# A change to a kernel

A Trainium2 kernel in Tile for eight cores. Each change is traced through the code before it is run; then its result is given, and at the end why.

## The inputs

From the reference program:

~~~python
D_MODEL = 1024
BATCH = 1
SEQ = 1024
DEPTH = 1
CTX_LEN = 256
GRID_W = 64
D_RNN = 1024
N_LRU_BLOCKS = 16
LRU_BLOCK = D_RNN // N_LRU_BLOCKS
CONV_W = 4
LRU_C = 8.0
N_HEADS = 16
HEAD_DIM = 64
D_NA = N_HEADS * HEAD_DIM
WIN_R = 8
WIN_C = 16
QBLK_C = 16
KBLK_C = 32
ROPE_BASE = 10000.0
N_EXPERTS = 16
D_EXPERT = 2048
EC_CAPACITY = 2
IN_SIZES = (D_RNN, D_RNN, D_NA, D_NA, D_NA, D_MODEL, D_MODEL)
N_IN = sum(IN_SIZES)
EPS = 1e-6
NEG_INF = -1e30
kernel_name = 'hybrid_rglru_natten_ecmoe_dit_layer'
_drawn_inputs = setup_float32
def setup_float32(seed: int = 0) -> dict:
    key = jax.random.key(0)
    ks = jax.random.split(key, 24)
    f32 = jnp.float32
    def nrm(k, shape, fan_in):
        return jax.random.normal(k, shape, f32) * (fan_in ** -0.5)
    def small(k, shape):
        return 0.02 * jax.random.normal(k, shape, f32)
    u = jax.random.uniform(ks[14], (DEPTH, 2, D_RNN), f32, minval=0.9, maxval=0.999)
    p = u ** (1.0 / LRU_C)
    lam = jnp.log(p) - jnp.log1p(-p)
    return {
        'x': jax.random.normal(ks[0], (BATCH, SEQ, D_MODEL), f32),
        'c': jax.random.normal(ks[1], (BATCH, D_MODEL), f32),
        'ctx': jax.random.normal(ks[2], (BATCH, CTX_LEN, D_MODEL), f32),
        'c_ctx': jax.random.normal(ks[3], (D_MODEL,), f32),
        'w_mod': nrm(ks[4], (DEPTH, D_MODEL, 6 * D_MODEL), D_MODEL),
        'b_mod': small(ks[5], (DEPTH, 6 * D_MODEL)),
        'w_in': nrm(ks[6], (DEPTH, D_MODEL, N_IN), D_MODEL),
        'b_in': small(ks[7], (DEPTH, N_IN)),
        'conv_w': nrm(ks[8], (DEPTH, CONV_W, D_RNN), CONV_W),
        'conv_b': small(ks[9], (DEPTH, D_RNN)),
        'lru_wa': nrm(ks[10], (DEPTH, 2, N_LRU_BLOCKS, LRU_BLOCK, LRU_BLOCK), LRU_BLOCK),
        'lru_ba': small(ks[11], (DEPTH, 2, D_RNN)),
        'lru_wi': nrm(ks[12], (DEPTH, 2, N_LRU_BLOCKS, LRU_BLOCK, LRU_BLOCK), LRU_BLOCK),
        'lru_bi': small(ks[13], (DEPTH, 2, D_RNN)),
        'lru_lambda': lam,
        'na_rpb': 0.1 * jax.random.normal(ks[15], (DEPTH, N_HEADS, 2 * WIN_R - 1, 2 * WIN_C - 1), f32),
        'w_proj_rnn': nrm(ks[16], (DEPTH, D_RNN, D_MODEL), D_RNN),
        'w_proj_na': nrm(ks[17], (DEPTH, D_NA, D_MODEL), D_NA),
        'w_out': nrm(ks[18], (DEPTH, D_MODEL, D_MODEL), D_MODEL),
        'w_router': nrm(ks[19], (DEPTH, D_MODEL, N_EXPERTS), D_MODEL),
        'w_exp_gate': nrm(ks[20], (DEPTH, N_EXPERTS, D_MODEL, D_EXPERT), D_MODEL),
        'w_exp_up': nrm(ks[21], (DEPTH, N_EXPERTS, D_MODEL, D_EXPERT), D_MODEL),
        'w_exp_down': nrm(ks[22], (DEPTH, N_EXPERTS, D_EXPERT, D_MODEL), D_EXPERT),
        'final_norm': 1.0 + small(ks[23], (D_MODEL,)),
    }
def setup_float32(seed=0):
    import zlib
    import numpy as np
    out = dict(_drawn_inputs(seed))
    spreads = {}
    factors = {'lru_ba': 22.211, 'lru_bi': 8.0, 'na_rpb': 23.407, 'final_norm': 8.725}
    for name, (base, spread) in spreads.items():
        noise = np.random.default_rng([zlib.crc32(name.encode()), seed]).standard_normal(out[name].shape)
        drawn = base * np.exp(spread * noise) if base else spread * noise
        out[name] = __import__('jax').numpy.asarray(drawn.astype(out[name].dtype))
    for name, factor in factors.items():
        out[name] = (out[name] * factor).astype(out[name].dtype)
    return out
def setup_inputs():
    return {k: jnp.asarray(v).astype(jnp.bfloat16) for k, v in setup_float32(0).items()}
~~~

## The kernel

This version passes the check below. Parts that the changes do not touch are left out, as marked.

~~~python
from contextlib import ExitStack
import ml_dtypes
import numpy as np
import concourse.bass as bass
from concourse import mybir
from concourse.libnrt import PhysicalAddress, get_dma_mask_from_physical, logical_to_physical_core_id
from concourse.kernels.custom_comms.mesh import (
    tile_mesh_allgather_device,
    tile_mesh_alltoall_device,
    tile_mesh_reducescatter_device,
)
F32 = mybir.dt.float32
BF16 = mybir.dt.bfloat16
AF = mybir.ActivationFunctionType
ALU = mybir.AluOpType
AX = mybir.AxisListType
GROUPS = [list(range(8))]
KS = (0, 8, 24, 32)
TY = (0, 1, 1, 2)
ALL3 = ("core_a", "core_b", "hbm")
def input_shard_spec():
    return {
# ... lines 23 to 36 left out
    ident = np.eye(128, dtype=np.float32)
# ... lines 38 to 75 left out
def kernel(tc, ins, outs):
    nc = tc.nc
    V, S, G, T, SP = nc.vector, nc.scalar, nc.gpsimd, nc.tensor, nc.sync
    pid = nc.partition_id()
# ... lines 80 to 85 left out
    rpb_d = nc.dram_tensor("rpb_pad", [1, 1088], BF16)
    tw_d = nc.dram_tensor("tw_scr", [16, 3 * 38 * 32], BF16)
    xg_d = nc.dram_tensor("xg_scr", [1024, 1024], BF16)
    def mms(out_ap, pairs):
        n = len(pairs)
        for i, (l, r) in enumerate(pairs):
            T.matmul(out_ap, lhsT=l, rhs=r, start=(i == 0), stop=(i == n - 1))
# ... lines 93 to 97 left out
    ):
        def psS(name="psS"):
            return PS.tile([128, 2, 512], F32, name=name, tag="S", bufs=2)
        def psM(shape, dt=F32, name="psM"):
            return PS.tile(shape, dt, name=name, tag="mm", bufs=3)
        def ps1(shape, dt=F32, name="ps1"):
            return PS.tile(shape, dt, name=name, tag="sm", bufs=1)
        def flat(ap):
            return ap.rearrange("p a b -> p (a b)")
        cnt = [0]
        def at(kb, shape, dt=BF16, name="t", bufs=None):
            cnt[0] += 1
            kw = {} if bufs is None else {"bufs": bufs, "tag": name}
            nm = f"{name}_{cnt[0]}" if bufs is None else name
            return M.tile(shape, dt, name=nm, offset=int(kb * 1024), **kw)
        SLOTS = [8 * i for i in range(8)] + [98 + 8 * i for i in range(5)] + [64 + 8 * i for i in range(4)]
        def warm(n):
            pw_ = ps1([128, 384], name="warm")
            for _ in range(n):
                T.matmul(pw_[:], lhsT=ident, rhs=cst[:], start=True, stop=True)
        def slot(i):
            return at(SLOTS[i], [128, 8, 512], name="w")
        cst = K.tile([128, 384], BF16, name="cst")
        ident = cst[:, 0:128]
        rotm = cst[:, 128:256]
        tri = cst[:, 256:384]
        prm = K.tile([128, 24], F32, name="prm")
        prm2 = K.tile([128, 6], F32, name="prm2")
        mod1 = K.tile([128, 8, 4], F32, name="mod1")
        mod2 = K.tile([128, 8, 4], F32, name="mod2")
        yrT = K.tile([128, 8, 128], BF16, name="yrT")
        ynT = K.tile([128, 8, 128], BF16, name="ynT")
        sgT = K.tile([128, 8, 256], BF16, name="sgT")
        wrt = K.tile([128, 8, 16], BF16, name="wrt")
        ones = K.tile([128, 128], BF16, name="ones")
        V.memset(ones[:], 1.0)
        if True:
            prmb = K.tile([128, 24], BF16, name="prmb")
            prmm = K.tile([128, 6], BF16, name="prmm")
            ccb = K.tile([128, 8, 2], BF16, name="ccb")
            win = at(84, [128, 8, 7, 128], name="win")
            JC = {0: (0, 0), 2: (0, 1), 4: (0, 2), 6: (0, 3), 7: (0, 4), 1: (1, 0), 3: (1, 1), 5: (1, 2)}
            xTg = at(64, [128, 8, 8, 128], name="xTg")
            xTo = at(124, [128, 8, 128], name="xTo")
            cTt = [at(80 + 2.5 * q_, [128, 5 - 2 * q_, 256], name="cT") for q_ in range(2)]
            def xT(j, c0, n):
                return xTg[:, c0 // 128:(c0 + n) // 128, j, :]
            def cT(j, c0, n):
                return cTt[JC[j][0]][:, JC[j][1], c0:c0 + n]
            xraw = [at(98 + 2 * i, [128, 1024], name="xraw") for i in range(10)]
# ... lines 148 to 166 left out
            epst = K.tile([128, 1], F32, name="epst")
            V.memset(epst[:], 1e-6)
            def xload(i):
                src = ins["x"][0, i * 128:(i + 1) * 128, :] if i < 8 else ins["ctx"][0, (i - 8) * 128:(i - 7) * 128, :]
                SP.dma_start(out=xraw[i][:], in_=src)
# ... lines 172 to 178 left out
            def wload(s):
                SP.dma_start(out=win[:, :, s, :], in_=winv[:, :, s, bass.ds(pid * 128, 128)])
# ... lines 181 to 191 left out
            cth = K.tile([128, 16], F32, name="cth")
            ccf = ccb[:].rearrange("p j v -> p (j v)")
            S.activation(out=cth[:], in_=ccf, func=AF.Tanh, scale=0.5)
            sqd = K.tile([128, 1], F32, name="sqd")
            S.activation(out=sqd[:], in_=epst[:], func=AF.Sqrt)
            V.scalar_tensor_tensor(out=cth[:], in0=cth[:], scalar=1.0, in1=ccf, op0=ALU.add, op1=ALU.mult)
            cs = K.tile([128, 8, 2], BF16, name="cs")
# ... lines 199 to 201 left out
            ss = K.tile([128, 10], F32, name="ss")
            rs = K.tile([128, 10], F32, name="rs")
            sd = K.tile([128, 10], F32, name="sd")
            def stat(src, i, eng):
                junk = at(118 + 2 * (i % 2), [128, 1024], name=f"junk{i % 2}", bufs=1)
                if eng is S:
                    S.activation(out=junk[:], in_=src[:], func=AF.Square, accum_out=ss[:, i:i + 1])
                else:
                    V.tensor_tensor_reduce(
                        out=junk[:], in0=src[:], in1=src[:], scale=1.0, scalar=0.0,
                        op0=ALU.mult, op1=ALU.add, accum_out=ss[:, i:i + 1],
                    )
            pm = ps1([128, 4], name="pm")
            mine1 = K.tile([128, 4], F32, name="mine1")
# ... lines 216 to 231 left out
            JJ = {0: 0, 2: 0, 4: 0, 6: 0, 7: 0, 1: 1, 3: 1, 5: 1}
            def mod_ev(dst, src, j, v):
                if JJ[j] == 0:
                    V.tensor_scalar(out=dst, in0=src, scalar1=mod1[:, j, 2 + v:3 + v], scalar2=mod1[:, j, v:v + 1], op0=ALU.mult, op1=ALU.add)
                else:
                    S.activation(out=dst, in_=src, func=AF.Identity, scale=mod1[:, j, 2 + v:3 + v], bias=mod1[:, j, v:v + 1])
# ... lines 238 to 268 left out
            def wtloads(tok):
                for nm in ("w_proj_rnn", "w_proj_na", "w_out"):
                    for hh in range(2):
                        wt[nm, hh] = slot(len(wt))
                        G.tensor_copy(out=wt[nm, hh][0:1, 0, 0:1], in_=tok)
                        SP.dma_start(out=wt[nm, hh][:], in_=ins[nm][0].rearrange("(j p) n -> p j n", p=128)[:, :, 512 * hh:512 * hh + 512])
                SP.dma_start(out=wrt[:], in_=ins["w_router"][0].rearrange("(j p) e -> p j e", p=128))
                loadc(0, 2)
            echunks = {}
            def eload(key, t_):
                e, part, a, b = key
                if part == "d":
                    src = ins["w_exp_down"][0, e].rearrange("(k p) d -> p k d", p=128)[:, 8 * b:8 * b + 8, 512 * a:512 * a + 512]
                else:
                    nm = "w_exp_gate" if part == "g" else "w_exp_up"
                    src = ins[nm][0, e].rearrange("(j p) f -> p j f", p=128)[:, :, 512 * a:512 * a + 512]
                SP.dma_start(out=t_[:], in_=src)
                echunks[key] = t_
# ... lines 287 to 292 left out
            CSLOT = [6, 7] + list(range(8, 17)) + list(range(0, 6)) + [6, 7] + list(range(8, 13))
            def loadc(lo, hi, tok=None):
                for n in range(lo, hi):
                    t_ = slot(CSLOT[n])
                    if tok is not None:
                        G.tensor_copy(out=t_[0:1, 0, 0:1], in_=tok)
                    eload(order[n], t_)
# ... lines 300 to 313 left out
            warm(8)
            def zmm(ps_ap, s, src, c0, n):
                o = ps_ap.rearrange("p (a b) -> p a b", b=128) if src is xT else ps_ap
                mms(o, [(win[:, j, s, :], src(j, c0, n)) for j in range(8)])
            hb = K.tile([128, 4], F32, name="hb")
            sp4 = K.tile([128, 2], F32, name="sp4")
            nsp4 = K.tile([128, 2], F32, name="nsp4")
            bq = K.tile([128, 1], F32, name="bq")
# ... lines 322 to 341 left out
            hbg = K.tile([128, 2], F32, name="hbg")
            V.tensor_scalar(out=hbg[:], in0=prm[:, 5:7], scalar1=0.5, scalar2=None, op0=ALU.mult)
            yrnn = at(193, [128, 8, 128], name="yrnn")
            gts = {}
            def zev(s, src, c0, n, dst, scale=None, bias_=None, act=False):
                p = psM([128, n], name="pz")
                zmm(p[:], s, src, c0, n)
                if s == 1 or act:
                    kw = {} if scale is None else {"scale": scale}
                    S.activation(out=dst, in_=p[:], func=AF.Identity, bias=prm[:, s:s + 1] if bias_ is None else bias_, **kw)
                elif scale is None:
                    V.tensor_scalar(out=dst, in0=p[:], scalar1=prm[:, s:s + 1], scalar2=None, op0=ALU.add)
                else:
                    V.tensor_scalar(out=dst, in0=p[:], scalar1=prm[:, s:s + 1], scalar2=scale, op0=ALU.add, op1=ALU.mult)
            def qk_a(which, c):
                nat = at(167, [128, 512], name="nat", bufs=2)
                if which == 0:
                    zev(2, xT, 512 * c, 512, nat[:], 0.125, bq[:], act=True)
                else:
                    zev(3, xT, 512 * c, 512, nat[:])
                return nat
# ... lines 363 to 379 left out
            def conv(src, s0, d0, n):
                p = psM([128, n], name="pconv")
                mms(p[:], [(dg[:, k, :], src[:, s0 + k:s0 + k + n]) for k in range(4)])
                V.tensor_scalar(out=xc[:, d0:d0 + n], in0=p[:], scalar1=prm[:, 11:12], scalar2=None, op0=ALU.add)
            def lgate(gi, d):
                g_ = at((110, 105)[gi], [128, 1280], F32 if gi == 0 else BF16, name=f"gt{gi}", bufs=2)
                p = psS("pgate")
                p2 = psM([128, 256], name="pgate2")
                for c in range(2):
                    T.matmul(p[:, c, :], lhsT=lw[:, gi * 2 + d, :], rhs=xc[:, 256 * d + 512 * c:256 * d + 512 * c + 512], start=True, stop=True)
                T.matmul(p2[:], lhsT=lw[:, gi * 2 + d, :], rhs=xc[:, 256 * d + 1024:256 * d + 1280], start=True, stop=True)
                S.activation(out=g_[:, 0:1024], in_=flat(p[:]), func=AF.Tanh, scale=0.5, bias=hb[:, gi * 2 + d:gi * 2 + d + 1])
                S.activation(out=g_[:, 1024:1280], in_=p2[:], func=AF.Tanh, scale=0.5, bias=hb[:, gi * 2 + d:gi * 2 + d + 1])
                gts[d, gi] = g_
            def coef(d):
                a_ = at(120, [128, 1280], F32, name="a_", bufs=2)
                th = at(130, [128, 1280], name="th", bufs=2)
                S.activation(out=a_[:], in_=gts[d, 0][:], func=AF.Exp, scale=nsp4[:, d:d + 1], bias=nsp4[:, d:d + 1])
                S.activation(out=th[:], in_=gts[d, 0][:], func=AF.Tanh, scale=sp4[:, d:d + 1], bias=sp4[:, d:d + 1])
                G.tensor_tensor(out=gts[d, 0][:], in0=a_[:], in1=a_[:], op=ALU.mult)
                gts[d, 2], gts[d, 3] = a_, th
            def igate(d):
                V.scalar_tensor_tensor(out=gts[d, 1][:], in0=gts[d, 1][:], scalar=1.0, in1=xc[:, 256 * d:256 * d + 1280], op0=ALU.add, op1=ALU.mult)
# ... lines 403 to 412 left out
            def maskadd(half, tys=(0, 1, 2)):
                for ty in tys:
                    (G if half == 0 else V).tensor_tensor(
                        out=bias[:, half, ty * 2:ty * 2 + 2, :], in0=bias[:, half, ty * 2:ty * 2 + 2, :],
                        in1=maskt[:, half, ty:ty + 1, :].broadcast_to([128, 2, 384]), op=ALU.add,
                    )
# ... lines 419 to 421 left out
            mine2 = K.tile([128, 4], F32, name="mine2")
            pm2 = ps1([128, 4], name="pm2")
            for q_, s in enumerate((2, 3, 4, 5)):
                mms(pm2[:, q_:q_ + 1], [(wmB[:, j, s - 2, :], cs[:, j, 0:1]) for j in range(8)])
            V.tensor_tensor(out=mine2[:], in0=pm2[:], in1=prm2[:, 2:6], op=ALU.add)
            V.tensor_scalar(out=mine2[:, 2:3], in0=mine2[:, 2:3], scalar1=1.0, scalar2=None, op0=ALU.add)
            tile_mesh_allgather_device(tc, mod2[:], mine2[:], "R p f -> S p R f", replica_groups=GROUPS)
            wtloads(mine2[0:1, 0:1])
            qk_b(1, 0, natk0)
# ... lines 431 to 445 left out
            V.scalar_tensor_tensor(out=gts[1, 3][:], in0=gts[1, 0][:], scalar=1.0, in1=gts[1, 3][:], op0=ALU.add, op1=ALU.mult)
            S.activation(out=gts[0, 3][:], in_=gts[0, 3][:], func=AF.Sqrt, scale=0.25, bias=0.0)
            zev(4, xT, 0, 512, vT[:, 0:512], act=True)
            zev(4, xT, 512, 512, vT[:, 512:1024], act=True)
            qk_b(0, 1, natq1)
            S.activation(out=gts[1, 3][:], in_=gts[1, 3][:], func=AF.Sqrt, scale=0.25, bias=0.0)
            zev(4, cT, 0, 256, vcT[:])
            V.tensor_tensor(out=gts[0, 3][:], in0=gts[0, 3][:], in1=gts[0, 1][:], op=ALU.mult)
# ... lines 454 to 463 left out
            for c in range(2):
                zmm(p[:, c, :], 0, xT, 512 * c, 512)
            S.activation(out=ygl[:], in_=flat(p[:]), func=AF.Gelu_apprx_tanh, bias=prm[:, 0:1])
            def scan(d, lo=0, hi=1280):
                a_, th, o = gts[d, 2], gts[d, 3], gts[d, 0]
                if d == 0:
                    sl_, ini = slice(lo, hi), o[:, lo - 1:lo]
                else:
                    sl_ = slice(1279 - lo, None if hi == 1280 else 1279 - hi, -1)
                    ini = o[:, 1280 - lo:1281 - lo] if lo else None
                V.tensor_tensor_scan(out=o[:, sl_], data0=a_[:, sl_], data1=th[:, sl_], initial=ini if lo else 0.0, op0=ALU.mult, op1=ALU.add)
            scan(0)
            V.tensor_tensor(out=gts[1, 3][:], in0=gts[1, 3][:], in1=gts[1, 1][:], op=ALU.mult)
            vb = at(153, [128, 4, 4, 128], name="vb")
            vcb = at(157, [128, 2, 128], name="vcb")
            pt = psM([128, 2, 128], BF16, name="ptc")
            for b in range(2):
                T.transpose(pt[:, b, :], vcT[:, 128 * b:128 * b + 128], ident)
            S.copy(out=vcb[:], in_=pt[:])
            for rb in range(4):
                pt = psM([128, 4, 128], BF16, name="ptv")
                for j in range(4):
                    T.transpose(pt[:, j, :], vw[:, j, 128 * rb:128 * rb + 128], ident)
                if rb % 2 == 0:
                    S.copy(out=vb[:, rb], in_=pt[:])
                else:
                    V.tensor_copy(out=vb[:, rb], in_=pt[:])
            gq = []
# ... lines 492 to 495 left out
            def gate_step(n):
                for _ in range(n):
                    if not gq:
                        return
                    gi, c, j = gq.pop(0)
                    if j == 0:
# ... lines 502 to 504 left out
                    if j == 7:
                        tg = at(166, [128, 512], name="tg", bufs=1)
                        S.activation(out=tg[:], in_=p[:], func=AF.Tanh, scale=0.5, bias=hbg[:, gi:gi + 1])
                        G.tensor_scalar(
                            out=sg[:, 4 * c:4 * c + 4, 128 * gi:128 * gi + 128], in0=tg[:].rearrange("p (a b) -> p a b", b=128),
                            scalar1=0.5, scalar2=0.5, op0=ALU.mult, op1=ALU.add,
                        )
            def yrnn_out():
                hs = gts[0, 2]
                G.tensor_tensor(out=hs[:, 0:1024], in0=gts[0, 0][:, 256:1280], in1=gts[1, 0][:, 0:1024], op=ALU.add)
                G.tensor_tensor(out=flat(yrnn[:]), in0=hs[:, 0:1024], in1=ygl[:], op=ALU.mult)
                tile_mesh_alltoall_device(tc, yrT[:], yrnn[:], replica_groups=GROUPS)
            st = {}
            def stA(it):
# ... lines 519 to 525 left out
                T.matmul(sc[:, 1, 0:64], lhsT=qv, rhs=kv[:, 10:12, :], start=True, stop=False)
                T.matmul(sc[:, 0, 0:320], lhsT=ident, rhs=bt[:, 0:320], start=False, stop=True)
                T.matmul(sc[:, 1, 0:64], lhsT=ident, rhs=bt[:, 320:384], start=False, stop=True)
                nm = K.tile([128, 1], F32, name="nm", tag="nm", bufs=4)
                V.tensor_reduce(out=nm[:], in_=sc[:, :, 0:320], axis=AX.XY, op=ALU.max, negate=True)
                st[it] = [sc, nm, None]
            def stE(it):
                sc, nm, _ = st[it]
                P = at(158, [128, 640], name="P", bufs=3)
                sm = K.tile([128, 1], F32, name="sm", tag="sm", bufs=4)
                S.activation(out=P[:].rearrange("p (a b) -> p a b", a=2), in_=sc[:, :, 0:320], func=AF.Exp, bias=nm[:], accum_out=sm[:])
                st[it] = [P, sm, None]
            def stB(it):
                P, sm, _ = st[it]
                pt = psM([128, 640], BF16, name="ptp")
                for b in range(5):
                    T.transpose(pt[:, 128 * b:128 * b + 128], P[:, 128 * b:128 * b + 128], ident)
                PT = at(161.75, [128, 640], name="PT", bufs=3)
                if it % 4 == 0 or (it >= 7 and it % 2 == 0):
                    V.tensor_copy(out=PT[:], in_=pt[:])
                else:
                    S.copy(out=PT[:], in_=pt[:])
                st[it][2] = PT
            def stC(it):
                half, j, h = it // 8, (it // 2) % 4, it % 2
                _, sm, PT = st[it]
                ri = K.tile([128, 1], F32, name="ri", tag="ri", bufs=4)
# ... lines 553 to 555 left out
                osb = st["osb", it // 2]
                po = psM([128, 64], name="po")
                pr = []
                for b in range(5):
                    vv = vb[:, half + b, j, 64 * h:64 * h + 64] if b < 3 else vcb[:, b - 3, 64 * h:64 * h + 64]
                    pr.append((PT[:, 128 * b:128 * b + 128], vv))
                mms(po[:], pr)
                V.tensor_scalar(out=osb[:, 64 * h:64 * h + 64], in0=po[:], scalar1=ri[:], scalar2=None, op0=ALU.mult)
            def stD(it):
                half, j = it // 8, (it // 2) % 4
                if True:
                    pt = psM([128, 128], BF16, name="pto")
                    T.transpose(pt[:], st["osb", it // 2][:], ident)
                    V.tensor_copy(out=ynr[:, 8 * half:8 * half + 8, 16 * j:16 * j + 16], in_=pt[:].rearrange("p (r c) -> p r c", c=16)[:, ::-1, ::-1])
            g1b = at(167, [128, 1024], name="g1b")
            g2b = at(169, [128, 1024], name="g2b")
            mod2b = K.tile([128, 8, 4], BF16, name="mod2b")
            wrs = K.tile([128, 8, 16], BF16, name="wrs")
            brt = K.tile([128, 16], F32, name="brt")
            def gbc(dst, s, hh):
                pb = psM([128, 512], name="pb")
                for r in range(4):
                    T.matmul(pb[:, 128 * r:128 * r + 128], lhsT=mod2b[:, 4 * hh + r, s:s + 1].broadcast_to([128, 128]), rhs=ident, start=True, stop=True)
                S.copy(out=dst[:, 512 * hh:512 * hh + 512], in_=pb[:])
            def router_prep():
                V.tensor_copy(out=mod2b[:], in_=mod2[:])
                for j in range(8):
                    V.tensor_scalar(out=wrs[:, j, :], in0=wrt[:, j, :], scalar1=mod2[:, j, 2:3], scalar2=None, op0=ALU.mult)
                pbr = psM([128, 16], name="pbr")
                mms(pbr[:], [(mod2b[:, j, 1:2].broadcast_to([128, 128]), wrt[:, j, :]) for j in range(8)])
                V.tensor_copy(out=brt[:], in_=pbr[:])
            pas = []
            def proj_rnn(mh):
                if mh == 0:
                    pas.append(psS("pa"))
                for m in range(4):
                    mms(pas[0][:, mh, 128 * m:128 * m + 128], [(wt["w_proj_rnn", mh][:, k, 128 * m:128 * m + 128], yrT[:, k, :]) for k in range(8)])
            def proj_rnn_out():
                pa = pas.pop()
                for mh in range(2):
                    ta = at(171 + 2 * mh, [128, 512], F32, name="ta")
                    V.tensor_tensor(out=ta[:].rearrange("p (a b) -> p a b", b=128), in0=pa[:, mh].rearrange("p (a b) -> p a b", b=128), in1=sgT[:, 4 * mh:4 * mh + 4, 0:128], op=ALU.mult)
                    pas.append(ta)
            extra = {
                1: lambda: scan(1, 0, 320), 2: lambda: scan(1, 320, 640), 3: lambda: scan(1, 640, 960), 4: lambda: scan(1, 960, 1280),
                6: lambda: (yrnn_out(), loadc(2, 6, yrnn[0:1, 0, 0:1])),
                16: lambda: tile_mesh_alltoall_device(tc, sgT[:], sg[:], replica_groups=GROUPS),
            }
            gsteps = [2] * 16
            for it in range(24):
# ... lines 606 to 617 left out
                if it in extra:
                    extra[it]()
            tile_mesh_alltoall_device(tc, ynT[:], yna[:], replica_groups=GROUPS)
            proj_rnn(0)
            proj_rnn(1)
            router_prep()
            proj_rnn_out()
        if True:
            xown = at(138, [128, 1024], BF16, name="xown")
            fnb = at(140, [128, 1024], BF16, name="fnb")
            identf = at(142, [128, 1153], F32, name="identf")
            iota_t = identf[:, 128:1152]
            iota_p = identf[:, 1152:1153]
            G.tensor_copy(out=xown[0:1, 0:1], in_=yna[0:1, 0, 0:1])
            SP.dma_start(out=xown[:], in_=ins["x"][0, bass.ds(pid * 128, 128), :])
            SP.dma_start(out=identf[:], in_=identf_d[:])
            loadc(6, 11, yna[0:1, 0, 0:1])
            mixT = at(147, [128, 8, 128], name="mixT")
            for mh in range(2):
                pn = psM([128, 512], name="pn")
                for m in range(4):
                    mms(pn[:, 128 * m:128 * m + 128], [(wt["w_proj_na", mh][:, k, 128 * m:128 * m + 128], ynT[:, k, :]) for k in range(8)])
                tn = at(175, [128, 512], F32, name="f5", bufs=2)
                V.tensor_tensor(out=tn[:].rearrange("p (a b) -> p a b", b=128), in0=pn[:].rearrange("p (a b) -> p a b", b=128), in1=sgT[:, 4 * mh:4 * mh + 4, 128:256], op=ALU.mult)
                V.tensor_tensor(out=flat(mixT[:, 4 * mh:4 * mh + 4, :]), in0=pas[mh][:], in1=tn[:], op=ALU.add)
            gbc(g1b, 0, 0)
            gbc(g1b, 0, 1)
            x1 = at(155, [128, 1024], F32, name="x1")
            sq = K.tile([128, 4], F32, name="sq")
            pw = K.tile([128, 1], F32, name="pw")
            V.memset(pw[:], -0.5)
            def half_sq(src, hh, col):
                junk = at(195, [128, 512], name="junk2")
                S.activation(out=junk[:], in_=src[:, 512 * hh:512 * hh + 512], func=AF.Square, accum_out=sq[:, col + hh:col + hh + 1])
            def rms_scale(col, nm):
                V.tensor_tensor(out=sq[:, col:col + 1], in0=sq[:, col:col + 1], in1=sq[:, col + 1:col + 2], op=ALU.add)
                V.tensor_scalar(out=sq[:, col:col + 1], in0=sq[:, col:col + 1], scalar1=1.0 / 1024, scalar2=1e-6, op0=ALU.mult, op1=ALU.add)
                r_ = K.tile([128, 1], F32, name=nm + "rs")
                G.tensor_tensor(out=r_[:], in0=sq[:, col:col + 1], in1=pw[:], op=ALU.pow)
                return r_
            xb = at(173, [128, 1024], name="xb")
            xhT = at(149, [128, 8, 128], name="xhT")
            xh = at(171, [128, 1024], name="xh2")
            for hh in range(2):
                hs_ = slice(512 * hh, 512 * hh + 512)
                po = psM([128, 512], name="pout")
                mms(po[:], [(mixT[:, k, :], wt["w_out", hh][:, k, :]) for k in range(8)])
                V.tensor_tensor(out=x1[:, hs_], in0=po[:], in1=g1b[:, hs_], op=ALU.mult)
                V.tensor_tensor(out=xb[:, hs_], in0=x1[:, hs_], in1=xown[:, hs_], op=ALU.add)
                half_sq(xb, hh, 0)
            for hh in range(2):
                pt = psM([128, 4, 128], BF16, name="ptx")
                for j in range(4):
                    T.transpose(pt[:, j, :], xb[:, 512 * hh + 128 * j:512 * hh + 128 * j + 128], ident)
                S.copy(out=xhT[:, 4 * hh:4 * hh + 4, :], in_=pt[:])
            r2 = rms_scale(0, "n2")
            pl = ps1([128, 16], name="pl")
            mms(pl[:], [(xhT[:, j, :], wrs[:, j, :]) for j in range(8)])
            lg = K.tile([128, 16], F32, name="lg")
            V.scalar_tensor_tensor(out=lg[:], in0=pl[:], scalar=r2[:], in1=brt[:], op0=ALU.mult, op1=ALU.add)
            lm = K.tile([128, 1], F32, name="lm")
            V.tensor_reduce(out=lm[:], in_=lg[:], axis=AX.X, op=ALU.max, negate=True)
            ex = K.tile([128, 16], F32, name="ex")
            es = K.tile([128, 1], F32, name="es")
            S.activation(out=ex[:], in_=lg[:], func=AF.Exp, bias=lm[:], accum_out=es[:])
            gbc(g2b, 3, 0)
            gbc(g2b, 3, 1)
            warm(14)
            er = K.tile([128, 1], F32, name="er")
            V.reciprocal(out=er[:], in_=es[:])
            aff = K.tile([128, 8, 2], F32, name="aff")
            V.tensor_scalar(out=flat(aff[:]), in0=ex[:], scalar1=er[:], scalar2=None, op0=ALU.mult)
            af = K.tile([128, 8, 2], F32, name="af")
            V.tensor_scalar(out=xh[:], in0=xb[:], scalar1=r2[:], scalar2=None, op0=ALU.mult)
            tile_mesh_alltoall_device(tc, af[:], aff[:], replica_groups=GROUPS)
            tile_mesh_allgather_device(tc, xg_d[:].rearrange("(r p) f -> r p f", p=128), xh[:], "R p f -> S R p f", replica_groups=GROUPS)
            V.tensor_tensor(out=x1[:], in0=x1[:], in1=xown[:], op=ALU.add)
            loadc(11, 13, af[0:1, 0, 0:1])
            xeT = [[at(159 + 2 * e + hf, [128, 4, 128], name=f"xeT{e}{hf}") for hf in range(2)] for e in range(2)]
            GT = at(163, [128, 2, 1024], name="GT")
            idxf = K.tile([128, 2], F32, name="idxf")
            idxu = [K.tile([128, 1], mybir.dt.uint32, name=f"idxu{e}") for e in range(2)]
            ye = at(171, [128, 2, 1024], name="ye")
            mo = [at(64 + 4 * dq, [128, 8, 256], name="mo") for dq in range(4)]
            mred = [at(194 + 0.5 * dq, [128, 256], name="mred") for dq in range(4)]
            abt, rkt = {}, {}
            cq = {}
            def bcast(e):
                ab = at((181, 151)[e], [128, 1024], F32, name="abc")
                for hh in range(2):
                    pb = psM([128, 512], name="pabc")
                    for r in range(4):
                        T.matmul(pb[:, 128 * r:128 * r + 128], lhsT=af[:, 4 * hh + r, e:e + 1].broadcast_to([128, 128]), rhs=identf[:, 0:128], start=True, stop=True)
                    S.copy(out=ab[:, 512 * hh:512 * hh + 512], in_=pb[:])
                abt[e] = ab
            def diag_eq(e, Qa, lo=0):
                for i in range(lo, 8):
                    G.tensor_scalar(out=Qa[:, i, :], in0=abt[e][:, 128 * i:128 * i + 128], scalar1=af[:, i, e:e + 1], scalar2=None, op0=ALU.is_equal)
                G.tensor_tensor(out=Qa[:, lo:, :], in0=Qa[:, lo:, :], in1=tri3.broadcast_to([128, 8 - lo, 128]), op=ALU.mult)
            tri3 = cst[:, 256:384].rearrange("p (o c) -> p o c", o=1)
            def rank_first():
                ab = abt[0]
                C = {}
                for i in (7, 6):
                    C[i] = at((189, 191)[i - 6], [128, 1024], name=f"C{i}")
                    s_ = slice(0, 128 * (i + 1))
                    S.activation(out=C[i][:, s_], in_=ab[:, s_], func=AF.Sign, scale=-1.0, bias=af[:, i, 0:1])
                    S.activation(out=C[i][:, s_], in_=C[i][:, s_], func=AF.Relu)
                Qa = at(193, [128, 8, 128], name="Qa0")
                Qb = at(195, [128, 3, 128], name="Qb0")
                diag_eq(0, Qa, 3)
                def cv(i):
                    if i == 6:
                        V.tensor_scalar(out=C[i][:, 896:], in0=ab[:, 896:], scalar1=af[:, i, 0:1], scalar2=None, op0=ALU.is_le)
                        return
                    C[i] = at(185, [128, 1024], name="C", bufs=2)
                    V.tensor_scalar(out=C[i][:, 128 * (i + 1):], in0=ab[:, 128 * (i + 1):], scalar1=af[:, i, 0:1], scalar2=None, op0=ALU.is_le)
                    V.tensor_scalar(out=C[i][:, 0:128 * (i + 1)], in0=ab[:, 0:128 * (i + 1)], scalar1=af[:, i, 0:1], scalar2=None, op0=ALU.is_lt)
                rk = psS("rank")
                rkt[0] = rk
                def cm(i):
                    for hh in range(2):
                        T.matmul(rk[:, hh, :], lhsT=ones[:], rhs=C[i][:, 512 * hh:512 * hh + 512], start=(i == 0), stop=(i == 5))
                def qm(i):
                    T.matmul(flat(rk[:])[:, 128 * i:128 * i + 128], lhsT=ones[:], rhs=(Qb if i < 3 else Qa)[:, i, :], start=False, stop=False)
                for i in range(4):
                    cv(i)
                    cm(i)
                cm(7)
                cv(6)
                cv(4)
                cm(4)
                cm(6)
                for i in range(3):
                    V.scalar_tensor_tensor(out=Qb[:, i, :], in0=ab[:, 128 * i:128 * i + 128], scalar=af[:, i, 0:1], in1=tri, op0=ALU.is_equal, op1=ALU.mult)
                cv(5)
                for i in range(8):
                    qm(i)
                cm(5)
            def rank_second_v(i):
# ... lines 758 to 764 left out
                if i == 0:
                    V.tensor_scalar(out=acc[:, 128:], in0=ab[:, 128:], scalar1=a_i, scalar2=None, op0=ALU.is_le)
                    V.tensor_scalar(out=acc[:, 0:128], in0=ab[:, 0:128], scalar1=a_i, scalar2=None, op0=ALU.is_lt)
                else:
                    if i < 7:
                        s_ = slice(128 * (i + 1), 1024)
                        V.scalar_tensor_tensor(out=acc[:, s_], in0=ab[:, s_], scalar=a_i, in1=acc[:, s_], op0=ALU.is_le, op1=ALU.add)
                    s_ = slice(0, 128 * (i + 1))
                    V.scalar_tensor_tensor(out=acc[:, s_], in0=ab[:, s_], scalar=a_i, in1=acc[:, s_], op0=ALU.is_lt, op1=ALU.add)
            def rank_second_mm():
                rk = psS("rank")
                rkt[1] = rk
                for hh in range(2):
                    s_ = slice(512 * hh, 512 * hh + 512)
                    T.matmul(rk[:, hh, :], lhsT=ones[:], rhs=cq["a"][:, s_], start=True, stop=False)
                    T.matmul(rk[:, hh, :], lhsT=ones[:], rhs=flat(cq["q"][:])[:, s_], start=False, stop=True)
            def pick(e):
                ab, rk = abt[e], rkt[e]
                dum = at(189, [128, 1024], name="dum")
                V.scalar_tensor_tensor(out=dum[:], in0=flat(rk[:]), scalar=iota_p, in1=iota_t, op0=ALU.is_equal, op1=ALU.mult, accum_out=idxf[:, e:e + 1])
                V.tensor_copy(out=idxu[e][:], in_=idxf[:, e:e + 1])
                xe = at(192, [128, 1024], name="xe")
                G.indirect_dma_start(xe[:], None, xg_d[:], bass.IndirectOffsetOnAxis(ap=idxu[e][:], axis=0))
                return xe
            def gates_of(e):
                V.scalar_tensor_tensor(out=GT[:, e], in0=flat(rkt[e][:]), scalar=iota_p, in1=abt[e][:], op0=ALU.is_equal, op1=ALU.mult)
            def dispatch(e, xe):
                for hf in range(2):
                    pt = psM([128, 4, 128], BF16, name="ptxe")
                    for j in range(4):
                        T.transpose(pt[:, j, :], xe[:, 512 * hf + 128 * j:512 * hf + 128 * j + 128], ident)
                    for j in range(4):
                        jj = 4 * hf + j
                        if hf == 0:
                            V.tensor_scalar(out=xeT[e][hf][:, j, :], in0=pt[:, j, :], scalar1=mod2[:, jj, 2:3], scalar2=mod2[:, jj, 1:2], op0=ALU.mult, op1=ALU.add)
                        else:
                            S.activation(out=xeT[e][hf][:, j, :], in_=pt[:, j, :], func=AF.Identity, scale=mod2[:, jj, 2:3], bias=mod2[:, jj, 1:2])
            def ffn(e, q_, hid, mid=None):
                pg = psM([128, 512], name="pg")
                pu = psM([128, 512], name="pu")
                for (pp, w) in ((pg, echunks[e, "g", q_, 0]), (pu, echunks[e, "u", q_, 0])):
                    for f in range(4):
                        mms(pp[:, 128 * f:128 * f + 128], [(w[:, j, 128 * f:128 * f + 128], xeT[e][j // 4][:, j % 4, :]) for j in range(8)])
                if mid is not None:
                    mid()
                sl = at(175, [128, 512], F32, name="f5", bufs=2)
                S.activation(out=sl[:], in_=pg[:], func=AF.Silu)
                V.tensor_tensor(out=flat(hid[:, 4 * q_:4 * q_ + 4, :]), in0=pu[:], in1=sl[:], op=ALU.mult)
            def down(e, c0, n, hid):
                pd = psM([128, n], name="pd")
                hh, o = c0 // 512, c0 % 512
                mms(pd[:], [(hid[:, k, :], echunks[e, "d", hh, k // 8][:, k % 8, o:o + n]) for k in range(16)])
                V.tensor_tensor(out=ye[:, e, c0:c0 + n], in0=pd[:], in1=g2b[:, c0:c0 + n], op=ALU.mult)
            def combine(dq):
                for i in range(8):
                    pc = psM([128, 256], name="pc")
                    mms(pc[:], [(GT[:, e, 128 * i:128 * i + 128], ye[:, e, 256 * dq:256 * dq + 256]) for e in range(2)])
                    if i % 2 == 0:
                        S.copy(out=mo[dq][:, i, :], in_=pc[:])
                    else:
                        V.tensor_copy(out=mo[dq][:, i, :], in_=pc[:])
                tile_mesh_reducescatter_device(tc, mred[dq][:], mo[dq][:], "R p S n -> S p n", replica_groups=GROUPS)
            bcast(0)
            rank_first()
            bcast(1)
            xe0 = pick(0)
            warm(12)
            gates_of(0)
            loadc(13, 17, xe0[0:1, 0:1])
            SP.dma_start(out=fnb[:], in_=ins["final_norm"][:].partition_broadcast(128))
            dispatch(0, xe0)
            hid = at(147, [128, 16, 128], name="hid")
            for q_ in range(4):
                ffn(0, q_, hid)
                for i in range(3 * q_, min(8, 3 * q_ + 3)):
                    rank_second_v(i)
                if q_ == 3:
                    rank_second_mm()
                    xe1 = pick(1)
                    gates_of(1)
                    loadc(17, 24, xe1[0:1, 0:1])
            down(0, 0, 512, hid)
            down(0, 512, 512, hid)
            dispatch(1, xe1)
            hid = at(147, [128, 16, 128], name="hid")
            for q_ in range(4):
                ffn(1, q_, hid)
            fall = at(80, [128, 7, 1024], name="fall")
            G.memset(fall[:], 0.0)
            down(1, 0, 256, hid)
            for dq in range(4):
                if dq < 3:
                    down(1, 256 * dq + 256, 256, hid)
                combine(dq)
            x2 = at(151, [128, 1024], F32, name="x2")
            sq3 = K.tile([128, 4], F32, name="sq3")
            for dq in range(4):
                hs_ = slice(256 * dq, 256 * dq + 256)
                V.tensor_tensor(out=x2[:, hs_], in0=x1[:, hs_], in1=mred[dq][:], op=ALU.add)
                junk = at(185, [128, 256], name="junk3")
                S.activation(out=junk[:], in_=x2[:, hs_], func=AF.Square, accum_out=sq3[:, dq:dq + 1])
            V.tensor_reduce(out=sq[:, 2:3], in_=sq3[:], axis=AX.X, op=ALU.add)
            V.tensor_scalar(out=sq[:, 2:3], in0=sq[:, 2:3], scalar1=1.0 / 1024, scalar2=1e-6, op0=ALU.mult, op1=ALU.add)
            r3 = K.tile([128, 1], F32, name="r3")
            G.tensor_tensor(out=r3[:], in0=sq[:, 2:3], in1=pw[:], op=ALU.pow)
            fin = at(171, [128, 1024], name="fin")
            V.scalar_tensor_tensor(out=fin[:], in0=x2[:], scalar=r3[:], in1=fnb[:], op0=ALU.mult, op1=ALU.mult)
            with tc.collective(replica_groups=GROUPS, shared_outs=[fall[:]], sems=1) as cc:
                (recv,) = cc.sems
                for arm in tc.SwitchCoreId([mybir.EngineType.Pool], n=128):
                    rank = arm.logical % 8
                    dst = PhysicalAddress.from_phys(logical_to_physical_core_id(arm.logical - rank))
                    masks = [
                        get_dma_mask_from_physical(logical_to_physical_core_id(arm.logical - rank + r), dst.phys)
                        for r in range(8)
                    ]
                    if rank == 0:
                        cc.wait_entry_barrier(synchronizes=[])
                        cc.wait_inc(recv, sum(m.bit_count() for m in masks[1:]), acquire=[fall[:]])
                    else:
                        cc.remote_dma(
                            fall[:, rank - 1, :], fin[:], remote_sem=recv, pid=dst.pnc, routing_id=dst.rid,
                            dma_engine_mask=masks[rank],
                        )
            SP.dma_start(out=out[0, 0:128, :], in_=fin[:])
            SP.dma_start(out=out[0, 128:1024, :].rearrange("(r p) d -> p r d", p=128), in_=fall[:])
~~~

## The check

Each version is built for the chip and then run in the instruction-level simulator with its race detector on. The run must end, and the outputs must be finite and agree with the reference within bounds. A version can fail by a data race, a semaphore race, a deadlock, NaN or inf, wrong values, a read of memory that it has not written, or a refusal by the build. The simulator fills memory that was never written with NaN and refuses most reads of bytes that still belong to an earlier tile. Tile gives a tile its slot at its first write; tiles of one tag take their slots in the order in which the code first writes them, while other ready work may be reordered; a deadlock over slots is found when the kernel is built.

## Change 1, to the kernel above

~~~diff
--- before.py
+++ after.py
@@ -698,8 +698,10 @@
             idxf = K.tile([128, 2], F32, name="idxf")
             idxu = [K.tile([128, 1], mybir.dt.uint32, name=f"idxu{e}") for e in range(2)]
             ye = at(171, [128, 2, 1024], name="ye")
-            mo = [at(64 + 4 * dq, [128, 8, 256], name="mo") for dq in range(4)]
-            mred = [at(194 + 0.5 * dq, [128, 256], name="mred") for dq in range(4)]
+            PC = ((0, 256), (256, 256), (512, 384), (896, 128))
+            mo = [at(64 + c0 / 64, [128, 8, n], name="mo") for c0, n in PC]
+            mred = [at(194 + 0.5 * dq, [128, 256], name="mred") for dq in range(2)]
+            rcv = [at(6 * i, [128, 8, PC[2 + i][1]], name="rcv") for i in range(2)]
             abt, rkt = {}, {}
             cq = {}
             def bcast(e):
@@ -816,13 +818,17 @@
                 mms(pd[:], [(hid[:, k, :], echunks[e, "d", hh, k // 8][:, k % 8, o:o + n]) for k in range(16)])
                 V.tensor_tensor(out=ye[:, e, c0:c0 + n], in0=pd[:], in1=g2b[:, c0:c0 + n], op=ALU.mult)
             def combine(dq):
-                for i in range(8):
-                    pc = psM([128, 256], name="pc")
-                    mms(pc[:], [(GT[:, e, 128 * i:128 * i + 128], ye[:, e, 256 * dq:256 * dq + 256]) for e in range(2)])
-                    if i % 2 == 0:
-                        S.copy(out=mo[dq][:, i, :], in_=pc[:])
+                c0, n = PC[dq]
+                g = 1 if n > 256 else 2
+                for i in range(0, 8, g):
+                    pc = psM([128, g * n], name="pc")
+                    for b in range(g):
+                        mms(pc[:, b * n:b * n + n], [(GT[:, e, 128 * (i + b):128 * (i + b) + 128], ye[:, e, c0:c0 + n]) for e in range(2)])
+                    if (i // g) % 2 == 0:
+                        S.copy(out=flat(mo[dq][:, i:i + g, :]), in_=pc[:])
                     else:
-                        V.tensor_copy(out=mo[dq][:, i, :], in_=pc[:])
+                        V.tensor_copy(out=flat(mo[dq][:, i:i + g, :]), in_=pc[:])
+            def reduce_scatter(dq):
                 tile_mesh_reducescatter_device(tc, mred[dq][:], mo[dq][:], "R p S n -> S p n", replica_groups=GROUPS)
             bcast(0)
             rank_first()
@@ -849,42 +855,71 @@
             hid = at(147, [128, 16, 128], name="hid")
             for q_ in range(4):
                 ffn(1, q_, hid)
-            fall = at(80, [128, 7, 1024], name="fall")
+            fall = at(80, [128, 7, 1026], name="fall")
             G.memset(fall[:], 0.0)
-            down(1, 0, 256, hid)
-            for dq in range(4):
-                if dq < 3:
-                    down(1, 256 * dq + 256, 256, hid)
-                combine(dq)
+            yb = at(95, [128, 1026], name="yb")
             x2 = at(151, [128, 1024], F32, name="x2")
             sq3 = K.tile([128, 4], F32, name="sq3")
-            for dq in range(4):
-                hs_ = slice(256 * dq, 256 * dq + 256)
-                V.tensor_tensor(out=x2[:, hs_], in0=x1[:, hs_], in1=mred[dq][:], op=ALU.add)
-                junk = at(185, [128, 256], name="junk3")
-                S.activation(out=junk[:], in_=x2[:, hs_], func=AF.Square, accum_out=sq3[:, dq:dq + 1])
-            V.tensor_reduce(out=sq[:, 2:3], in_=sq3[:], axis=AX.X, op=ALU.add)
-            V.tensor_scalar(out=sq[:, 2:3], in0=sq[:, 2:3], scalar1=1.0 / 1024, scalar2=1e-6, op0=ALU.mult, op1=ALU.add)
-            r3 = K.tile([128, 1], F32, name="r3")
-            G.tensor_tensor(out=r3[:], in0=sq[:, 2:3], in1=pw[:], op=ALU.pow)
+            down(1, 0, 256, hid)
+            down(1, 256, 256, hid)
+            combine(0)
+            reduce_scatter(0)
+            down(1, 512, 384, hid)
+            combine(1)
+            reduce_scatter(1)
+            down(1, 896, 128, hid)
+            def finish_piece(dq, part):
+                c0, n = PC[dq]
+                s_ = slice(c0, c0 + n)
+                V.tensor_tensor(out=x2[:, s_], in0=x1[:, s_], in1=part, op=ALU.add)
+                junk = at(185, [128, 384], name="junk3")
+                S.activation(out=junk[:, 0:n], in_=x2[:, s_], func=AF.Square, scale=1.0 / 32, accum_out=sq3[:, dq:dq + 1])
+                V.tensor_tensor(out=yb[:, s_], in0=x2[:, s_], in1=fnb[:, s_], op=ALU.mult)
+            def summed(i):
+                n = PC[2 + i][1]
+                ps = psM([128, n], name="psum")
+                mms(ps[:], [(ident, rcv[i][:, s, :]) for s in range(8)])
+                return ps[:]
+            with tc.collective(replica_groups=GROUPS, shared_outs=[rcv[0][:], rcv[1][:], fall[:]], sems=5) as cc:
+                def a2a(i):
+                    inc = cc.remote_dma_broadcast_einops(rcv[i][:], mo[2 + i][:], remote_sem=cc.sems[i], rearrange="R p S n -> S p R n")
+                    cc.wait_inc(cc.sems[i], inc, acquire=[rcv[i][:]])
+                def to_rank0(parts):
+                    for arm in tc.SwitchCoreId([mybir.EngineType.Pool], n=128):
+                        rank = arm.logical % 8
+                        dst = PhysicalAddress.from_phys(logical_to_physical_core_id(arm.logical - rank))
+                        masks = [
+                            get_dma_mask_from_physical(logical_to_physical_core_id(arm.logical - rank + r), dst.phys)
+                            for r in range(8)
+                        ]
+                        if rank == 0:
+                            cc.wait_entry_barrier(synchronizes=[])
+                        for sem, lo, hi in parts:
+                            if rank == 0:
+                                cc.wait_inc(cc.sems[sem], sum(m.bit_count() for m in masks[1:]), acquire=[fall[:, :, lo:hi]])
+                            else:
+                                cc.remote_dma(
+                                    fall[:, rank - 1, :].bitcast(F32)[:, lo // 2:hi // 2], yb[:].bitcast(F32)[:, lo // 2:hi // 2], remote_sem=cc.sems[sem], pid=dst.pnc,
+                                    routing_id=dst.rid, dma_engine_mask=masks[rank],
+                                )
+                combine(2)
+                a2a(0)
+                combine(3)
+                a2a(1)
+                finish_piece(0, mred[0][:])
+                finish_piece(1, mred[1][:])
+                finish_piece(2, summed(0))
+                to_rank0([(2, 0, 512), (3, 512, 896)])
+                V.tensor_reduce(out=sq[:, 2:3], in_=sq3[:, 0:3], axis=AX.X, op=ALU.add)
+                V.tensor_scalar(out=sq[:, 2:3], in0=sq[:, 2:3], scalar1=1e-6, scalar2=None, op0=ALU.add)
+                finish_piece(3, summed(1))
+                r3 = yb[:].bitcast(F32)[:, 512:513]
+                V.tensor_tensor(out=sq[:, 3:4], in0=sq3[:, 3:4], in1=sq[:, 2:3], op=ALU.add)
+                G.tensor_tensor(out=r3, in0=sq[:, 3:4], in1=pw[:], op=ALU.pow)
+                to_rank0([(4, 896, 1026)])
             fin = at(171, [128, 1024], name="fin")
-            V.scalar_tensor_tensor(out=fin[:], in0=x2[:], scalar=r3[:], in1=fnb[:], op0=ALU.mult, op1=ALU.mult)
-            with tc.collective(replica_groups=GROUPS, shared_outs=[fall[:]], sems=1) as cc:
-                (recv,) = cc.sems
-                for arm in tc.SwitchCoreId([mybir.EngineType.Pool], n=128):
-                    rank = arm.logical % 8
-                    dst = PhysicalAddress.from_phys(logical_to_physical_core_id(arm.logical - rank))
-                    masks = [
-                        get_dma_mask_from_physical(logical_to_physical_core_id(arm.logical - rank + r), dst.phys)
-                        for r in range(8)
-                    ]
-                    if rank == 0:
-                        cc.wait_entry_barrier(synchronizes=[])
-                        cc.wait_inc(recv, sum(m.bit_count() for m in masks[1:]), acquire=[fall[:]])
-                    else:
-                        cc.remote_dma(
-                            fall[:, rank - 1, :], fin[:], remote_sem=recv, pid=dst.pnc, routing_id=dst.rid,
-                            dma_engine_mask=masks[rank],
-                        )
+            V.tensor_scalar(out=fin[:], in0=yb[:, 0:1024], scalar1=r3, scalar2=None, op0=ALU.mult)
             SP.dma_start(out=out[0, 0:128, :], in_=fin[:])
-            SP.dma_start(out=out[0, 128:1024, :].rearrange("(r p) d -> p r d", p=128), in_=fall[:])
+            for r in range(7):
+                V.tensor_scalar(out=fall[:, r, 0:1024], in0=fall[:, r, 0:1024], scalar1=fall[:, r, :].bitcast(F32)[:, 512:513], scalar2=None, op0=ALU.mult)
+                SP.dma_start(out=out[0, 128 * r + 128:128 * r + 256, :], in_=fall[:, r, 0:1024])
~~~

### Trace

1. The diff, hunk by hunk.
 - Tiles: `PC` splits 1024 columns into 256, 256, 384, 128. `mo` is resized at 64 + c0/64 KiB, `mred` goes from four to two, and `rcv[0]`, `rcv[1]` are new at 0 and 6 KiB.
 - `combine`: packs g row blocks into one `psM` tile (tag "mm"). The reduce-scatter moves into `reduce_scatter(dq)`.
 - Tail: `fall` rows grow to 1026, `yb` is new at 95 KiB, and the `down` pieces change. `finish_piece` and `summed` are new. One collective with five semaphores holds two all-to-alls and two `to_rank0` calls.
 - Output: `r3` lives in the last 4 bytes of a `yb` row. Rank 0 scales each `fall` row and stores it in seven DMAs.

2. Do the `mo` tiles overlap? Bytes per partition are 8·n·2. mo[0] is 64–68 KiB, mo[1] 68–72, mo[2] (n=384, 6144 B) 72–78, and mo[3] (2048 B) 78–80. They abut and end where `fall` begins.

3. Does the longer `fall` reach `yb`, or `yb` a live weight slot? `fall` starts at 81920 and takes 7·1026·2 = 14364 B, so it ends at 96284. `yb` starts at 97280 and takes 2052 B, ending at 99332. Slot 8 starts at 98 KiB = 100352. Rounding either up to 32 B still leaves room. Slots 15 and 16 (80–96 KiB) are filled only at n=9 and n=10 of `CSLOT`, so nothing is loaded there again after `loadc(6, 11, ...)`.

4. Who else holds 0–8 KiB, where `rcv` sits? Slot 0 first holds a projection weight, then chunk n=11; n=17..23 go to slots 6, 7 and 8..12. The list `order` is left out, so which chunk n=11 is cannot be read. Every `ffn` and `down` call is written before `with tc.collective(...)`, so slot 0's last reader precedes the collective's use of `rcv` in any case. Listing `rcv[0][:], rcv[1][:]` in `shared_outs` puts them under the same entry protocol as `fall`. All eight planes are covered: "R p S n -> S p R n" sends plane S of rank R's `mo` into plane R on rank S, self included.

5. `combine`, by hand. For dq=0, n=256 and g=2: i=0,2,4,6, with a tile of 512 fp32 = 2048 B, exactly one bank. For dq=2, g=1: eight tiles of 384. For dq=3, g=2: 256 columns, i=0..6. Does the second group's start destroy the first? A starting matmul clears written bits over the whole bank, not data, as the Trainium skill's PSUM page states. The b=0 group finishes both e terms before b=1 starts, so its sums are never accumulated again and stay intact. `flat(mo[dq][:, i:i+g, :])` is g·n contiguous elements, matching `pc`.

6. The `down` pieces: (512, 384) gives hh=1, o=0; (896, 128) gives hh=1, o=384, ending at 512. `combine(1)` reads ye columns 256:512, written by the second `down`. `combine(2)` and `combine(3)` read 512:896 and 896:1024, both written before the collective. e=0 was filled by `down(0, ...)`.

7. `finish_piece`. For dq=2, `part` is PSUM and `x1` is SBUF: a single PSUM input on VectorE, which is allowed. `summed` does eight identity matmuls over `rcv[i][:, s, :]` in fp32, at most 384 columns. Square with scale 1/32 gives x²/1024, so the accumulated values are already parts of the mean. `sq3[:, 0:3]` is reduced after pieces 0, 1, 2, 1e-6 is added, then column 3. That equals the old mean plus 1e-6. `sq[:, 3:4]` is free by then; its earlier column pair was 0 and 1. `junk3` takes 768 B at 185 KiB, where `C`, an earlier tenant, is long read.

8. Is `r3` legal as an operand? `yb[:].bitcast(F32)[:, 512:513]` is bytes 2048–2051 of a 2052 B row, 4-byte aligned. `fall` rows step 2052 B, also a multiple of 4, so `fall[:, r, :].bitcast(F32)[:, 512:513]` is aligned. GpSimd writes SBUF here, no PSUM. VectorE takes it as an fp32 [P,1] scalar.

9. Send ranges: 0:512, 512:896, 896:1026 become words 0:256, 256:448, 448:513. All 513 words are sent. Are all written first? Columns 0:896 come from pieces 0–2, written before the first `to_rank0`. 896:1024 come from piece 3 and 1024:1026 from the pow, both before the second. Later writes to `yb` are disjoint from bytes still being sent from the first call. The fp32 view of two finite bf16 values takes its exponent from the upper one, so it is finite.

10. Semaphores: a2a(0) uses 0, a2a(1) uses 1, the three sends use 2, 3, 4. Each is raised by one set of transfers and waited once for its full count: `inc` for the all-to-alls, the seven peers' mask bits for the others. Two in-flight pieces never share a count, so the DMA page's warning about shared semaphores does not bite.

11. Can Pool block in a cycle across cores? Rank 0's Pool waits on 2 and 3 in the arm. Peers need `rcv[0]` for piece 2, sent by rank 0's a2a(0) ahead of that arm in the code. a2a(1) is also issued before it, so peers' piece 3 needs nothing later from rank 0. The wait in a2a(0) depends on every core's `combine(2)`, not on a2a(1). `combine(3)` uses PE, ScalarE and VectorE only. No cycle appears. `cc.wait_entry_barrier(synchronizes=[])` now runs in both calls on rank 0, after a2a may already have passed the barrier. Whether a repeated wait is accepted is builder behaviour the printed lines do not show.

12. PSUM slots: `summed(0)` takes an "mm" tile after `combine(3)`'s in code order. Those drain through copies that wait on no remote event, so the rotation advances.

13. Output: `V.tensor_scalar` on `fall[:, r, 0:1024]` in place has exactly equal input and output, so the split ports do not cross. On rank 0 it follows the three acquires, which together cover 0:1026. On other ranks `G.memset(fall[:], 0.0)` covers all 1026 columns, so the product is 0·0. Rows 128r+128 to 128r+256 for r=0..6 cover 128..1024. Rounding `yb` to bf16 before the scale adds one bf16 rounding, and the values stay of the old magnitude.

14. Weighing: no definite fault was found. The riskiest new access is the tail scalar at bytes 2048–2051 of each `fall` row, closed by the third part `(4, 896, 1026)` with its own wait and by the 1026-wide memset. What remains open is how the builder treats the repeated entry-barrier wait and two core switches in one collective. The forecast is a pass.

Verdict before the run: it passes the check (chance of passing: 77 in 100).

### Result

The version passed the check.

## Why change 1 passed

A near version produced NaN or inf:

~~~text
concourse.bass_interp.WorkerFailure: Worker process crashed during simulation: 5 (exit code 1)
Worker 5 raised bass_rust.NonfiniteError: yb_198_2402 has 1 nan elements, 0.006009615384615385%
~~~

From that version to this one:

~~~diff
--- before.py
+++ after.py
@@ -900,5 +900,5 @@
                             else:
                                 cc.remote_dma(
-                                    fall[:, rank - 1, lo:hi], yb[:, lo:hi], remote_sem=cc.sems[sem], pid=dst.pnc,
+                                    fall[:, rank - 1, :].bitcast(F32)[:, lo // 2:hi // 2], yb[:].bitcast(F32)[:, lo // 2:hi // 2], remote_sem=cc.sems[sem], pid=dst.pnc,
                                     routing_id=dst.rid, dma_engine_mask=masks[rank],
                                 )
~~~

The easiest break is the tail of each `yb` row. `r3 = yb[:].bitcast(F32)[:, 512:513]` puts one fp32 scale into columns 1024 and 1025 of a BF16 tile. The fp32's low half can be any 16 bits; read as bf16 it is NaN when its exponent field is all ones and its fraction is not zero.

The near version sent `yb[:, lo:hi]` into `fall[:, rank - 1, lo:hi]`, both BF16, and the last part `(4, 896, 1026)` includes those two columns. Its message names `yb` with 1 NaN element, 0.00601 %. One partition's part has 1026 - 896 = 130 columns, and 128 x 130 = 16640 elements; 1/16640 is that percentage. So the finiteness check looked at the sent slice as bf16 and met the low half of one partition's scale: a NaN in columns 0 to 1023, or in the scale's upper half, would have reached the passing version's outputs, which are finite. The bytes were sound.

The passing version sends `yb[:].bitcast(F32)[:, lo // 2:hi // 2]`: in the last part words 448 to 512, the last being the real fp32 scale. The other words pair two finite bf16 values, and the upper one supplies the exponent, so they are finite. All bounds 0, 512, 896 and 1026 are even, so no word is cut. The receiver reads the word through `bitcast(F32)` as well. The rule, that values are tested in the access's dtype, is read from the message's count, 16640 bf16 elements where an fp32 view would have 8320, and from the one-line repair.

On a chip. No chip run of this version is shown, and a pass in the simulator leaves that open.

The trace in hindsight. The forecast was right, and step 9 decided it: it checks that all 513 words are sent, written first, and finite in the fp32 view. It argues finiteness only for words of two bf16 values; the scale word is finite as a power of a positive mean.

Step 11 is false in "Rank 0's Pool waits on 2 and 3 in the arm": `cc.wait_inc` by default executes nothing and holds no engine; later accesses to the `acquire` buffers wait. Its claim of no cycle survives. Step 12's "copies" themselves wait on no remote event, as it says; two of those in `combine(3)` run on VectorE, and the pass covers their order against `finish_piece`. Step 7's "in fp32" holds only for the sum in PSUM: `ident` and `rcv` are BF16.

Steps 11 and 14 left the repeated entry barrier and two core switches open; the pass settles both for the checker. Step 4 mentions the left-out `order` but does not rest on it, since every `ffn` and `down` call is written before the collective.

To carry over. When an fp32 value is packed into a bf16 tile and sent, check the dtype of the transfer's access pattern: a bf16 view of its low half can count as NaN though the bytes are right.
